# A change to a kernel

A Trainium2 kernel in raw Bass. Each change is traced through the code before it is run; then its result is given, and at the end why.

## The inputs

From the reference program:

~~~python
D_MODEL = 1024
BATCH = 1
SEQ = 256
DEPTH = 2
N_META = 16
BLOCK = 128
SSD_HEADS = 8
SSD_HEAD_DIM = 64
SSD_D = SSD_HEADS * SSD_HEAD_DIM
SSD_GROUPS = 2
SSD_STATE = 64
SSD_CONV = 4
SSD_CONV_DIM = SSD_D + 2 * SSD_GROUPS * SSD_STATE
FOX_HEADS = 4
FOX_HEAD_DIM = 64
FOX_D = FOX_HEADS * FOX_HEAD_DIM
MLA_HEADS = 4
MLA_Q_LORA = 256
MLA_KV_LORA = 128
MLA_NOPE = 64
MLA_ROPE = 32
MLA_V = 64
MLA_D = MLA_HEADS * MLA_V
ROPE_THETA = 10000.0
D_MIX = SSD_D + FOX_D + MLA_D
IN_SIZES = [SSD_D, SSD_CONV_DIM, SSD_HEADS,
            FOX_D, FOX_D, FOX_D, FOX_HEADS,
            MLA_Q_LORA, MLA_KV_LORA, MLA_ROPE]
N_IN = sum(IN_SIZES)
IN_SPLITS = [int(s) for s in np.cumsum(IN_SIZES)[:-1]]
D_FF = 2816
ALPHA = (2 * DEPTH) ** 0.25
BETA = (8 * DEPTH) ** -0.25
EPS = 1e-5
POOL_WIDTH = D_MODEL // 4
FOURIER_WIDTH = D_MODEL // 4
ATTN_WIDTH = D_MODEL // 2
POOL_WINDOWS = (2, 4, 8, 16)
N_POOL_GROUPS = len(POOL_WINDOWS)
POOL_GROUP_DIM = POOL_WIDTH // N_POOL_GROUPS
def setup_inputs(seed=0):
    out = dict(first_inputs(seed))
    for name, value in second_inputs(seed + 1).items():
        if name != "x":
            out[name + "_2"] = value
    return out
def setup_inputs(seed=0):
    import zlib
    import numpy as np
    out = dict(_drawn_inputs(seed))
    spreads = {}
    factors = {'conv_b': 3.887,
     'd_skip': 8.0,
     'ssd_norm_g': 5.646,
     'mla_q_norm_g': 8.0,
     'mla_kv_norm_g': 8.0,
     'lam_k1_2': 5.152,
     'lam_k2_2': 8.0}
    for name, (base, spread) in spreads.items():
        noise = np.random.default_rng([zlib.crc32(name.encode()), seed]).standard_normal(out[name].shape)
        drawn = base * np.exp(spread * noise) if base else spread * noise
        out[name] = __import__('jax').numpy.asarray(drawn.astype(out[name].dtype))
    for name, factor in factors.items():
        out[name] = (out[name] * factor).astype(out[name].dtype)
    return out
~~~

## The kernel

This version passes the check below. Parts that the changes do not touch are left out, as marked.

~~~python
from contextlib import ExitStack
import numpy as np
import concourse.bass as bass
from concourse import mybir
F32 = mybir.dt.float32
F32R = mybir.dt.float32r
ALU = mybir.AluOpType
ACT = mybir.ActivationFunctionType
AX_X = mybir.AxisListType.X
P = 128
D = 1024
KD = D // P
DEPTH = 2
SEQ = 256
N_META = 16
T1 = SEQ + N_META
T2 = SEQ
# ... lines 18 to 24 left out
W_NARROW = KD * P
W_WIDE = HALF_F * P
IN1, IN2, OUTB = 20, 16, 8
UP_PAIRS, DOWN_PAIRS = NF, KD
FFN_PAIRS = UP_PAIRS + DOWN_PAIRS
# ... lines 30 to 37 stand in the diff
SSD_HEADS, FOX_HEADS, MLA_HEADS, HD, ROPE = 8, 4, 4, 64, 32
CONV = 4
# ... lines 40 to 47 left out
TRI = [0, 272, 416]
# ... lines 49 to 55 left out
S_W = sum(KEYS)
# ... lines 57 to 65 left out
P2 = {}
# ... lines 67 to 69 left out
    P2[_name] = _n
    _n += _w
P2_W = _n
PRM_W = max(P1_W, P2_W)
ATT_HEADS = 4
# ... lines 75 to 78 left out
CC = {}
# ... lines 80 to 84 left out
    CC[_name] = _n
    _n += _w
CC_W = _n
# ... lines 88 to 113 left out
        for pair in range(4):
            sel[row + pair, pair] = 1.0
        for pair in range(2):
# ... lines 117 to 149 left out
        self.sem, self.per_layer, self.start = sem, per_layer, start
    def at(self, layer, n):
        return layer * self.per_layer + (n + self.start)
def build(nc, hidden0, w_up, w_down, w_in1, w_out1, w_in2, w_out2, prm1, prm2, consts, out):
    with ExitStack() as ctx:
# ... lines 155 to 158 left out
        def signal(name, per_layer, start=0):
            return Signal(sem(name), per_layer, start)
        raw = sb("raw", [P, 2, 2 * W_WIDE])
        w_hi = sb("w_hi", [P, 2, 2 * W_WIDE], F32R)
        w_lo = sb("w_lo", [P, 2, 2 * W_WIDE], F32R)
# ... lines 164 to 168 left out
        rstd = sb("rstd", [P, T1])
        h = sb("h", [P, KD, T1])
        pj = sb("pj", [P, IN1, T1])
# ... lines 172 to 177 left out
        prm = sb("prm", [P, PRM_W])
        cst = sb("cst", [P, CC_W])
        std = sb("std", [P, 2, T1])
        h_sum = sb("h_sum", [P, T1])
        sq_sum = sb("sq_sum", [P, T1])
        neg_mean = sb("neg_mean", [P, T1])
        kept = sb("kept", [P, 2 * KD])
        small = sb("small", [P, 96])
# ... lines 186 to 191 left out
        ps = ctx.enter_context(nc.psum_tensor("ps", [P, 8, 512], F32))
        used = [0]
        def take(*shape):
            n = int(np.prod(shape))
            a = scr[:, used[0]:used[0] + n]
            used[0] += n
            assert used[0] <= SCRATCH
            if len(shape) == 2:
                a = a.rearrange("p (a b) -> p a b", a=shape[0])
            if len(shape) == 3:
                a = a.rearrange("p (a b c) -> p a b c", a=shape[0], b=shape[1])
            return a
        def con(name, w=128, rows=slice(0, P)):
            return cst[rows, CC[name]:CC[name] + w]
        def par(table, name, k=0, w=1, rows=slice(0, P)):
            return prm[rows, table[name] + k:table[name] + k + w]
# ... lines 208 to 210 left out
        xt_hi, xt_lo = chunks(x_hi_all, KD, T2), chunks(x_lo_all, KD, T2)
# ... lines 212 to 214 left out
        squares = [pj[:, 0, :], pj[:, 1, :], std[:, 1, :], silu[:, 0, :], silu[:, 1, :], prod[:, 0, :], prod[:, 1, :],
# ... lines 216 to 225 left out
        ident = con("ident")
# ... lines 227 to 243 left out
        lo_done = sem("lo_done")
        unit_used = sem("unit_used")
        xh_first = sem("xh_first")
        x_ready = sem("x_ready")
# ... lines 248 to 251 left out
        resid_ready = sem("resid_ready")
        mean_ready = sem("mean_ready")
# ... lines 254 to 261 left out
        plain_ready = sem("plain_ready")
        square_mean = sem("square_mean")
# ... lines 264 to 268 left out
        sq_summed = sem("sq_summed")
        ln_sq = sem("ln_sq")
        rms_sq = sem("rms_sq")
        var_ready = sem("var_ready")
        std_ready = sem("std_ready")
# ... lines 274 to 280 left out
        CREDIT, START = 2, 1
# ... lines 282 to 324 left out
        p_ready = signal("p_ready", PAIRS)
        t_ready = signal("t_ready", PAIRS)
# ... lines 327 to 333 stand in the diff
        uv_done = signal("uv_done", 1)
        cosine_ready = signal("cosine_ready", 1)
        f2_ready = signal("f2_ready", 1)
# ... lines 337 to 344 stand in the diff
        nm2_ready = signal("nm2_ready", 4 * ATT_HEADS)
        exp2_done = signal("exp2_done", ATT_HEADS)
        a2_ready = signal("a2_ready", ATT_HEADS)
        t2_ready = signal("t2_ready", ATT_HEADS)
        at2_ready = signal("at2_ready", ATT_HEADS)
        o2_ready = signal("o2_ready", ATT_HEADS)
# ... lines 351 to 380 left out
        cat_hi2 = hid_hi_all[:, 0:KD * T2].rearrange("p (k t) -> p k t", k=KD)
        cat_lo2 = hid_lo_all[:, 0:KD * T2].rearrange("p (k t) -> p k t", k=KD)
# ... lines 383 to 388 left out
        prob2 = take(2, 4, T2)
# ... lines 390 to 400 stand in the diff
                first = k if name == "crossg" else KD + k
                return kept[:, first:first + n]
            return par(P1, name, k, n)
        ROWS = slice(ROW0, P)
        head_rows = lambda hh: slice(64 * (hh % 2), 64 * (hh % 2) + 64)
        amax, nmax, asum, rsum = (small[:, 12 * i:12 * i + 12].rearrange("p (a b) -> p a b", a=3) for i in range(4))
        nmax1, asum1, rsum1 = (small[:, 12 * i:12 * i + 12].rearrange("p (a b) -> p a b", a=4) for i in range(1, 4))
        acoef = small[:, 48:49]
# ... lines 409 to 415 stand in the diff
        SEC2 = {"ffn1": 0, "in": FFN_T, "out": FFN_T + IN2 // 4, "ffn2": FFN_T + IN2 // 4 + OUTB // 4}
# ... lines 417 to 422 left out
        IN_BANKS, PAIR_BANK, T_BANK = 3, 3, 5
# ... lines 424 to 430 stand in the diff
        @block.sync
        def _(sp):
            def load_pair(j, src, width):
                sp.dma_start(raw[:, j, 0:2 * width], src).then_inc(raw_landed[j], 16)
            def section(turn0, n, src, width, next_src, next_width):
                with sp.Fori(0, n - 1) as it:
                    for j in range(2):
                        sp.wait_ge(lo_done, turn0 * 4 + it * 4 + (2 * j + 2))
# ... lines 439 to 457 left out
            def load_part(k0, k1, landed):
                dst = raw[:, 0, 0:2 * W_NARROW].rearrange("p (u w) -> p u w", u=2)[:, :, k0 * P:k1 * P]
# ... lines 460 to 474 left out
            for c, (k0, k1) in enumerate(OUT_PARTS):
                sp.wait_ge(out_ready, c + 1)
                sp.dma_start(out[:, k0:k1, :], pj[:, k0:k1, 0:T2]).then_inc(stored, 16)
            sp.wait_ge(stored, 16 * len(OUT_PARTS))
        @block.tensor
        def _(pe):
            mm = nc.tensor.matmul
            tr = nc.tensor.transpose
            def three(dst, j, cols, xa, xb, first, last):
# ... lines 484 to 495 stand in the diff
            def first_pair(turn, event, bank, T, xs=None, before={}, order=range(KD), ready=x_ready):
                xa, xb = xs or x_of(T)
                pe.wait_ge(lo_done, turn * 4 + 2)
                for n, k in enumerate(order):
                    if n in before:
                        before[n]()
                    pe.wait_ge(ready, event * KD + (n + 1))
# ... lines 503 to 531 left out
            def up(q, turn0, event, T, after_first, before={}, opening=False):
# ... lines 533 to 541 left out
                with pe.Fori(0, (UP_T - 1) // 2) as half:
                    for i in range(4):
                        f, j = half * 4 + (2 + i), i % 2
                        pe.wait_ge(up_free, q * NF + f + (CREDIT - 1))
                        for u in range(2):
                            narrow_unit(turn0 + half * 2 + (1 + i // 2), j, u, ps[:, 2 * j + u, 0:T], T)
            def level_up(q, turn0, norm, T):
                N, xs = T + 2, (plain_hi, plain_lo)
                def unit(turn, j, u):
# ... lines 551 to 557 stand in the diff
                with pe.Fori(0, (UP_T - 1) // 2) as half:
                    for i in range(4):
                        f, j = half * 4 + (2 + i), i % 2
                        pe.wait_ge(up_free, q * NF + f + (CREDIT - 1))
                        for u in range(2):
                            unit(turn0 + half * 2 + (1 + i // 2), j, u)
            def crossing_up(q, turn0, event, norm, T):
# ... lines 565 to 579 stand in the diff
                        for u in range(2):
# ... lines 581 to 598 stand in the diff
                    for j in range(2):
                        pe.wait_ge(resid_ready, resid * KD + it * 2 + (j - 1 + CREDIT))
                        for u in range(2):
                            if isinstance(it, int) and j == 0:
                                pe.wait_ge(hid_ready, q * NF + (u + 1) * HALF_F)
                            pe.wait_ge(lo_done, turn0 * 4 + it * 4 + (2 * j + u + 1))
# ... lines 605 to 619 left out
            def mixer1(l, turn0, event):
                def block(i):
                    if i >= IN_BANKS:
                        pe.wait_ge(proj_scaled.sem, proj_scaled.at(l, i - IN_BANKS + 1))
                    narrow_unit(turn0 + i // 4, (i // 2) % 2, i % 2, ps[:, i % IN_BANKS, 0:N1], N1)
# ... lines 625 to 719 left out
                def att_s(pair):
# ... lines 721 to 730 left out
                    def dst(i, e):
# ... lines 732 to 753 left out
                def att_t(pair):
# ... lines 755 to 761 left out
                    for e in range(2):
                        bank, p = T_BANK + e, prob[:, (2 * pair + e) % 4, :]
# ... lines 764 to 766 left out
                    for e in range(2):
                        bank, p = T_BANK + e, prob[:, (2 * pair + e) % 4, :]
# ... lines 769 to 773 left out
                def att_o(pair):
# ... lines 775 to 795 left out
                    if Q_FIRST[l] == 0:
                        for o, p, hd in heads:
# ... lines 798 to 804 stand in the diff
                block(5)
# ... lines 806 to 842 left out
            def mixer2(l, turn0, event, norm):
                def block(i):
                    if i >= IN_BANKS:
                        pe.wait_ge(proj2_ready.sem, proj2_ready.at(l, i - IN_BANKS + 1))
                    narrow_unit(turn0 + i // 4, (i // 2) % 2, i % 2, ps[:, i % IN_BANKS, 0:T2], T2)
# ... lines 848 to 861 left out
                def fourier_out():
                    pe.wait_ge(f2_ready.sem, f2_ready.at(l, 1))
                    for b in range(2):
                        for k in range(2):
                            c = P2["fourw"] + 256 * k + P * b
                            last = mm(ps[:, 6, 256 * b:256 * b + T2], prm[:, c:c + P], y4[:, k, :],
                                      start=k == 0, stop=k == 1)
# ... lines 869 to 880 stand in the diff
                        pe.wait_ge(nm2_ready.sem, nm2_ready.at(l, 4 * hh))
                    for i in range(2):
                        for j in range(2):
# ... lines 884 to 897 stand in the diff
                        pe.wait_ge(at2_ready.sem, at2_ready.at(l, hh))
                    for i in range(2):
                        for k in range(2):
                            c = 256 * k + P * i
                            last = tr(ps[:, T2_BANK, c:c + P], attn[:, hh % 2, i, P * k:P * k + P], ident)
# ... lines 903 to 922 stand in the diff
                                  start=True, stop=True)
                    last.then_inc(o2_ss.sem, 1)
                first_pair(turn0, event, 0, T2)
# ... lines 926 to 964 stand in the diff
                mm(ps[:, 7, 0:T2], rstd[:, 0:P], rstd[:, 0:T2], start=True, stop=True)
# ... lines 966 to 979 left out
            for l in range(DEPTH):
# ... lines 981 to 988 left out
                pieces = mixer2(l, t0 + SEC2["in"], e0 + 1, l * 3 + 1)
# ... lines 990 to 996 stand in the diff
            def hi_unit(j, u, width):
                c = slice(u * width, (u + 1) * width)
                fn(w_hi[:, j, c], raw[:, j, c], ACT.Copy).then_inc(hi_done, 1)
            def split_hi(turn, j, width, wait_slot=True):
                act.wait_ge(raw_landed[j], turn * 16 + 16)
                if wait_slot:
                    act.wait_ge(unit_used, turn * 4 + (2 * j - 2 + START))
# ... lines 1004 to 1048 left out
            def square(norm, resid, m, T):
                act.wait_ge(resid_ready, resid * KD + (m + 1 + CREDIT))
                if isinstance(m, int):
                    dst, src = pj[:, KD + m, 0:T], h[:, m, T1 - T:T1]
                else:
                    dst, src = pj[:, bass.ds(m + KD, 1), 0:T], h[:, bass.ds(m, 1), T1 - T:T1]
# ... lines 1055 to 1235 left out
                def weights(unit):
                    hi_next(turn0 * 4 + unit)
# ... lines 1238 to 1247 left out
                    fn(row_l[ROWS, :], row_l[ROWS, :], ACT.Ln, bias=con("one", 1, ROWS)).then_inc(rows_ln.sem, 1)
# ... lines 1249 to 1285 left out
                def exps(n_):
                    act.wait_ge(nm_ready.sem, nm_ready.at(l, n_ + 1))
                    s = n_ % 4
                    for i, (t, n) in list(enumerate(QTILES))[Q_FIRST[l]:]:
                        p = prob[0:n, s, S_COL[i]:S_COL[i] + KEYS[i]]
                        last = fn(p, p, ACT.Exp, bias=nmax1[0:n, s, i:i + 1], scale=-1.0, accum_out=asum1[0:n, s, i:i + 1])
                    last.then_inc(exp_done.sem, 1)
# ... lines 1293 to 1403 left out
            def mixer2(l, turn0):
                def weights(unit):
                    turn, j, u = turn0 + unit // 4, (unit // 2) % 2, unit % 2
                    act.wait_ge(raw_landed[j], turn * 16 + 16)
                    act.wait_ge(unit_used, turn0 * 4 + (unit - 3 + START))
                    hi_unit(j, u, W_NARROW)
                def halves(bank):
                    return ps[:, bank, :].rearrange("p (a t) -> p a t", a=2)
# ... lines 1412 to 1414 left out
                def f_tokens():
                    act.wait_ge(pq_done.sem, pq_done.at(l, 1))
                    fn(first_row, ps[:, 6, 510:512], ACT.Copy)
                    fn(pq, ps[:, 5, :].rearrange("p (e d) -> p e d", e=4), ACT.Copy).then_inc(pq_ready.sem, 1)
# ... lines 1419 to 1424 left out
                def fourier_high():
                    act.wait_ge(f3_done.sem, f3_done.at(l, 1))
                    fn(cat_hi2[:, 2:4, :], halves(6), ACT.Copy).then_inc(cat2_hi.sem, 2)
# ... lines 1428 to 1434 stand in the diff
                    for c in range(4):
                        act.wait_ge(nm2_ready.sem, nm2_ready.at(l, 4 * hh + c + 1))
# ... lines 1437 to 1452 stand in the diff
                        .then_inc(o2_sq.sem, 1)
# ... lines 1454 to 1460 left out
                def att_high(hh):
                    act.wait_ge(att_cat.sem, att_cat.at(l, hh + 1))
                    fn(cat_hi2[:, 4 + hh, :], pj[:, Q[hh], 0:T2], ACT.Copy).then_inc(cat2_hi.sem, 1)
                weights(4)
# ... lines 1465 to 1506 stand in the diff
                att_high(3)
            def opening(landed, k0, k1, done, pieces):
                act.wait_ge(landed, 16)
                for u in range(2):
                    fn(first_part(w_hi, u, k0, k1), first_part(raw, u, k0, k1), ACT.Copy).then_inc(done, 1)
                for i in pieces:
                    act.wait_ge(h_in[i], 16)
                    for k in range(*H_PIECES[i]):
                        fn(x_hi[:, k, 0:T1], h[:, k, :], ACT.Copy).then_inc(xh_first, 1)
# ... lines 1516 to 1562 left out
        def _(dve):
# ... lines 1564 to 1576 left out
            def up(q, turn0, T, *last_waits, crossing=False):
                ha, hb = hid_of(T)
                def take(it, j):
                    gate, upb, half = ps[:, 2 * j, :], ps[:, 2 * j + 1, :], prod[:, j, 0:T]
                    dve.wait_ge(unit_used, turn0 * 4 + it * 4 + (2 * j + 1 + START))
                    v.tensor_tensor(silu[:, j, 0:T], gate[:, 0:T], rstd[:, 0:T], ALU.mult).then_inc(gate_ready, 1)
                    dve.wait_ge(unit_used, turn0 * 4 + it * 4 + (2 * j + 2 + START))
                    v.scalar_tensor_tensor(out=half, in0=upb[:, 0:T], scalar=0.5, in1=rstd[:, 0:T],
                                           op0=ALU.mult, op1=ALU.mult).then_inc(up_free, 1)
# ... lines 1586 to 1844 left out
                def scale(k):
                    c = h[:, k, T1 - T:T1]
                    last = v.tensor_tensor(c, c, rstd[:, 0:T], ALU.mult)
                    if k % 2 == 0:
                        dve.drain()
                        last = v.tensor_scalar(c, c, par(P1, "ln3g", k), par(P1, "ln3b", k), ALU.mult, ALU.add)
                    last.then_inc(normed, 1)
# ... lines 1852 to 1900 left out
                    v.tensor_tensor_scan(row_cum[ROWS, :], con("one", 1, ROWS).broadcast_to([P - ROW0, T1]),
                                         row_u[ROWS, :], 0.0, ALU.mult, ALU.add).then_inc(rows_ready.sem, 1)
# ... lines 1903 to 1951 left out
                def scale(i):
                    dve.wait_ge(unit_used, turn0 * 4 + (i + 1 + START))
                    block = ps[:, i % IN_BANKS, :]
                    v.tensor_copy(wblk[:, i:i + 1], block[:, T1:T1 + 1])
                    v.scalar_tensor_tensor(out=pj[:, i, :], in0=neg_mean[:], scalar=block[:, T1 + 1:T1 + 2],
                                           in1=block[:, 0:T1], op0=ALU.mult, op1=ALU.add)
                    dve.drain()
                    v.tensor_tensor(pj[:, i, :], pj[:, i, :], rstd[:], ALU.mult).then_inc(proj_scaled.sem, 1)
                def weights(unit):
                    lo_next(turn0 * 4 + unit)
# ... lines 1962 to 2131 left out
            def mixer2(l, turn0):
# ... lines 2133 to 2147 left out
                def fourier_low():
                    dve.wait_ge(cat2_hi.sem, cat2_hi.at(l, 2))
                    v.tensor_tensor(cat_lo2[:, 2:4, :], ps[:, 6, :].rearrange("p (a t) -> p a t", a=2),
                                    cat_hi2[:, 2:4, :].bitcast(F32), ALU.subtract).then_inc(x_ready, 2)
# ... lines 2152 to 2158 stand in the diff
                    dve.drain()
                    dve.wait_ge(s2_ready.sem, s2_ready.at(l, hh + 1))
                    s = hh % 2
                    for j in range(2):
                        for i in range(2):
                            c = 2 * j + i
                            v.tensor_tensor_reduce(out=prob2[:, s, c, :], in0=ps[:, S2_BANK + j, 256 * i:256 * i + T2],
                                                   in1=alibi[:, hh, i, :], scale=-ATT_SCALE, scalar=3.0e38,
                                                   op0=ALU.add, op1=ALU.min, accum_out=nmax[:, s, c:c + 1])\
                                .then_inc(nm2_ready.sem, 1)
                def difference(hh):
# ... lines 2170 to 2194 left out
                def scale(i):
                    dve.wait_ge(unit_used, turn0 * 4 + (i + 1 + START))
                    at = POOL_PAD if i in (A0, A0 + 1) else 0
                    v.tensor_tensor(pj[:, i, at:at + T2], ps[:, i % IN_BANKS, 0:T2], rstd[:, 0:T2], ALU.mult)\
                        .then_inc(proj2_ready.sem, 1)
                def weights(unit):
                    lo_unit(turn0 + unit // 4, (unit // 2) % 2, unit % 2, W_NARROW)
# ... lines 2202 to 2205 left out
                scale(2)
                weights(5)
# ... lines 2208 to 2257 stand in the diff
            dve.nop().then_inc(up_free, CREDIT)
            dve.nop().then_inc(resid_ready, CREDIT)
            def opening(k0, k1, hi, lo, pieces):
                for u in range(2):
                    dve.wait_ge(hi, u + 1)
                    v.tensor_tensor(first_part(w_lo, u, k0, k1), first_part(raw, u, k0, k1),
                                    first_part(w_hi, u, k0, k1).bitcast(F32), ALU.subtract).then_inc(lo, 1)
# ... lines 2265 to 2320 left out
            for k0, k1 in OUT_PARTS:
                dve.wait_ge(gained, k1)
                part = pj[:, k0:k1, 0:T2]
                v.tensor_tensor(part, part, rstd[:, 0:T2].rearrange("p (a t) -> p a t", a=1).broadcast_to([P, k1 - k0, T2]),
# ... lines 2325 to 2352 stand in the diff
                nc.gpsimd.tensor_tensor(fold[:, 0, :, :], early_half, late_half, ALU.add)
                nc.gpsimd.tensor_tensor(fold[:, 1, :, :], early_half, late_half, ALU.subtract).then_inc(folded.sem, 1)
# ... lines 2355 to 2397 left out
            nc.gpsimd.dma_start(cst[:, 0:CC_FIRST], consts[:, 0:CC_FIRST]).then_inc(consts_in, 16)
            for l in range(DEPTH):
# ... lines 2400 to 2402 left out
                nc.gpsimd.dma_start(prm[:, 0:P1_W], prm1[l]).then_inc(prm_in, 16)
                level_sums(l * 3, T1)
                spread_rows(l)
# ... lines 2406 to 2412 stand in the diff
            for l in range(DEPTH):
                pool.wait_ge(prm_free, l + 1)
                nc.gpsimd.dma_start(prm[:, 0:P2_W], prm2[l]).then_inc(prm_in, 16)
                rms_norm_sums(l * 3 + 1)
# ... lines 2417 to 2423 stand in the diff
def in_pairs(b):
# ... lines 2425 to 2474 left out
        last = l == DEPTH - 1
# ... lines 2476 to 2493 left out
    for hh in range(ATT_HEADS):
# ... lines 2495 to 2518 left out
~~~

## The check

Each version is built for the chip and then run in the instruction-level simulator with its race detector on. The run must end, and the outputs must be finite and agree with the reference within bounds. A version can fail by a data race, a semaphore race, a deadlock, NaN or inf, wrong values, a read of memory that it has not written, or a refusal by the build. The simulator fills memory that was never written with NaN and refuses most reads of bytes that still belong to an earlier tile.

## Change 1, to the kernel above

~~~diff
--- before.py
+++ after.py
@@ -30,8 +30,8 @@
 LAYER1_PAIRS = 2 * FFN_PAIRS + IN1 // 2 + OUTB // 2
 LAYER2_PAIRS = 2 * FFN_PAIRS + IN2 // 2 + OUTB // 2
 PAD_PAIRS = 2
-F0, A0 = 0, 10
-Q, K, V = (2, 4, 6, 8), (3, 5, 7, 9), (12, 13, 14, 15)
+F0, A0, V0 = 4, 10, 12
+Q, K, V = (0, 2, 6, 8), (1, 3, 7, 9), (12, 13, 14, 15)
 CAT_ORDER = (2, 3, 0, 1, 4, 5, 6, 7)
 MISC, CKV, CQ0, XBC0, Z0 = 0, 1, 2, 4, 15
 FQ, FK, FV = (10, 13), (11, 14), (12, 19)
@@ -327,7 +327,7 @@
         pt_ready = signal("pt_ready", PAIRS)
         o_ready = signal("o_ready", PAIRS)
         cat_hi = signal("cat_hi", KD)
-        proj2_ready = signal("proj2_ready", IN2)
+        proj2_ready = signal("proj2_ready", V0)
         folded = signal("folded", 1)
         pq_done = signal("pq_done", 1)
         pq_ready = signal("pq_ready", 1)
@@ -337,8 +337,10 @@
         f3_done = signal("f3_done", 1)
         pm_ready = signal("pm_ready", 1)
         py_done = signal("py_done", 1)
-        v_t = signal("v_t", ATT_HEADS)
-        v_ready = signal("v_ready", ATT_HEADS)
+        rstd_t = signal("rstd_t", 1)
+        rstd_column = signal("rstd_column", 1)
+        v_done = signal("v_done", 2)
+        v_ready = signal("v_ready", 4)
         lam_dot = signal("lam_dot", 1)
         lam_exp = signal("lam_exp", 1)
         s2_ready = signal("s2_ready", ATT_HEADS)
@@ -390,11 +392,12 @@
         attn = take(2, 2, T2)
         used[0] = NF * T1 + KD * T2
         vtok = take(2, 512)
-        attn_t = take(2, 2, T2)
         sqo = take(4, T2)
         poolm = take(2, T2)
         windows = [cst[:, CC["rest"] + 2 * T1 * i:CC["rest"] + 2 * T1 * (i + 1)].rearrange("p (a t) -> p a t", a=2)
                    for i in range(2)]
+        attn_t = cst[:, CC["rest"] + 4 * T1:CC["rest"] + 4 * T1 + 8 * T2].rearrange("p (h k t) -> p h k t", h=ATT_HEADS, k=2)
+        assert CC["rest"] + 4 * T1 + 8 * T2 <= CC_W
         y_squares = scr[:, 14 * T2:22 * T2].rearrange("p (k t) -> p k t", k=KD)
         def plain_par(name, k=0, n=1):
             if name in ("crossg", "crossb"):
@@ -409,7 +412,7 @@
         lam_s, lam_e, neg_lam = small[:, 49:51], small[:, 51:53], small[:, 53:54]
         g_lam = small[:, 54:58]
         rlam = small[:, 58:64].rearrange("p (a b) -> p a b", a=3)
-        first_row = small[:, 88:90]
+        first_row, rstd_tok = small[:, 88:90], small[:, 90:92]
         wcol, wblk = small[:, 64:68], small[:, 68:68 + IN1]
         FFN_T, UP_T, DOWN_T = FFN_PAIRS // 2, UP_PAIRS // 2, DOWN_PAIRS // 2
         SEC1 = {"ffn1": 0, "in": FFN_T, "out": FFN_T + IN1 // 4, "ffn2": FFN_T + IN1 // 4 + OUTB // 4}
@@ -424,7 +427,7 @@
         Y_BANK, YSS_BANK, X_BANK, V_BANK, O_BANK = (3, 4, 2, 5), (0, 2), (5, 6, 7), 7, (7, 7, 7, 1)
         O_SLOT, SSD_SLOT = (0, 1, 2, 7), 3
         OUT1_BANK, OUT2_BANK = 3, 2
-        S2_BANK, T2_BANK, O2_BANK, SS2_BANK = 3, 5, (6, 6, 4, 5), (0, 1)
+        S2_BANK, T2_BANK, O2_BANK, SS2_BANK, POOL_BANK = 3, 5, (6, 6, 4, 5), (1, 0), 7
         alibi = cst[:, CC["after"]:CC["after"] + AL_W].rearrange("p (h i k) -> p h i k", h=ATT_HEADS, i=2)
         assert CC["after"] + AL_W <= CC_FIRST
         block = ctx.enter_context(nc.Block())
@@ -484,12 +487,10 @@
                 mm(dst, w_lo[:, j, cols], xa, start=first, stop=False)
                 mm(dst, w_hi[:, j, cols], xb, start=False, stop=False)
                 return mm(dst, w_hi[:, j, cols], xa, start=False, stop=last)
-            def narrow_unit(turn, j, u, dst, T, xs=None, before={}):
+            def narrow_unit(turn, j, u, dst, T, xs=None):
                 xa, xb = xs or x_of(T)
                 pe.wait_ge(lo_done, turn * 4 + (2 * j + u + 1))
                 for k in range(KD):
-                    if k in before:
-                        before[k]()
                     c = u * W_NARROW + k * P
                     last = three(dst, j, slice(c, c + P), xa[:, k, 0:T], xb[:, k, 0:T], k == 0, k == KD - 1)
                 last.then_inc(unit_used, 1)
@@ -551,7 +552,7 @@
                     narrow_unit(turn, j, u, ps[:, 2 * j + u, 0:N], N, xs)
                 pe.wait_ge(up_free, q * NF + (CREDIT - 1))
                 first_pair(turn0, LEVEL_NORM[norm], 0, N, xs,
-                           {3: lambda: mean(norm, T), 5: lambda: level_variance(norm, T)}, ready=plain_ready)
+                           {2: lambda: mean(norm, T), 5: lambda: level_variance(norm, T)}, ready=plain_ready)
                 pe.wait_ge(up_free, q * NF + CREDIT)
                 for u in range(2):
                     unit(turn0, 1, u)
@@ -565,15 +566,16 @@
                 N, xs = T + 2, (plain_hi, plain_lo)
                 pe.wait_ge(up_free, q * NF + (CREDIT - 1))
                 first_pair(turn0, LEVEL_NORM[norm], 0, N, xs,
-                           {2: lambda: mean(norm, T), 4: lambda: level_variance(norm, T)}, ready=plain_ready)
+                           {1: lambda: mean(norm, T), 3: lambda: level_variance(norm, T)}, ready=plain_ready)
                 pe.wait_ge(up_free, q * NF + CREDIT)
                 for u in range(2):
                     narrow_unit(turn0, 1, u, ps[:, 2 + u, 0:N], N, xs)
                 pe.wait_ge(up_free, q * NF + (CREDIT + 1))
-                first_pair(turn0 + 1, event, 0, T)
+                first_pair(turn0 + 1, event, 0, T, None, {k + 2: lambda k=k: first_square(k) for k in range(KD - 2)})
+                last_squares()
                 pe.wait_ge(up_free, q * NF + (CREDIT + 2))
-                narrow_unit(turn0 + 1, 1, 0, ps[:, 2, 0:T], T, before={3: lambda: rms_mean_square(0)})
-                narrow_unit(turn0 + 1, 1, 1, ps[:, 3, 0:T], T)
+                for u in range(2):
+                    narrow_unit(turn0 + 1, 1, u, ps[:, 2 + u, 0:T], T)
                 with pe.Fori(2, UP_T) as it:
                     for j in range(2):
                         pe.wait_ge(up_free, q * NF + it * 2 + (j - 1 + CREDIT))
@@ -581,18 +583,29 @@
                             narrow_unit(turn0 + it, j, u, ps[:, 2 * j + u, 0:T], T)
             def level_variance(norm, T):
                 pe.wait_ge(sq_summed, norm + 1)
-                mm(ps[:, 7, 0:T], con("onesD"), sq_sum[:, 0:T], start=True, stop=True).then_inc(square_mean, 1)
+                mm(ps[:, 7, 0:T], con("onesD"), sq_sum[:, 0:T], start=True, stop=False)
+                pe.wait_ge(ln_sq, norm * KD + KD)
+                mm(ps[:, 7, 0:T], con("onesD"), squares[KD - 1][:, 0:T], start=False, stop=True).then_inc(square_mean, 1)
             def mean(norm, T):
                 pe.wait_ge(h_summed, norm + 1)
-                mm(ps[:, 6, 0:T], con("onesD"), h_sum[:, 0:T], start=True, stop=True).then_inc(mean_ready, 1)
+                mm(ps[:, 6, 0:T], con("onesD"), h_sum[:, 0:T], start=True, stop=False)
+                pe.wait_ge(resid_ready, norm * KD + (KD + CREDIT))
+                mm(ps[:, 6, 0:T], con("onesD"), h[:, KD - 1, T1 - T:T1], start=False, stop=True).then_inc(mean_ready, 1)
+            def mean_square(sums, last_square, n_squares, T):
+                pe.wait_ge(sq_summed, sums)
+                mm(ps[:, 7, 0:T], con("onesD"), sq_sum[:, 0:T], start=True, stop=False)
+                pe.wait_ge(last_square, n_squares)
+                mm(ps[:, 7, 0:T], con("onesD"), pj[:, 2 * KD - 1, 0:T], start=False, stop=True).then_inc(var_ready, 1)
             def rms_mean_square(norm):
-                pe.wait_ge(sq_summed, norm + 3 * DEPTH + 1)
-                mm(ps[:, 7, 0:T2], con("onesD"), sq_sum[:, 0:T2], start=True, stop=True).then_inc(var_ready, 1)
-            def last_mean_square():
-                pe.wait_ge(sq_summed, 6 * DEPTH + 1)
-                mm(ps[:, 7, 0:T2], con("onesD"), sq_sum[:, 0:T2], start=True, stop=False)
-                pe.wait_ge(rms_sq, (3 * DEPTH + 1) * KD)
-                mm(ps[:, 7, 0:T2], con("onesD"), pj[:, 2 * KD - 1, 0:T2], start=False, stop=True).then_inc(var_ready, 1)
+                mean_square(norm + 3 * DEPTH, rms_sq, norm * KD + KD, T2)
+            def first_square(k):
+                pe.wait_ge(rms_sq, k + 1)
+                last = mm(ps[:, 7, 0:T2], con("onesD"), y_squares[:, k, :], start=k == 0, stop=k == KD - 1)
+                if k == KD - 1:
+                    last.then_inc(var_ready, 1)
+            def last_squares():
+                for k in range(KD - 2, KD):
+                    first_square(k)
             def down(q, turn0, resid, T):
                 ha, hb = hid_of(T)
                 def turn(it):
@@ -798,7 +811,7 @@
                             last = mm(o[:, 0:N_META], v[0:N_META, 0, hd], p[0:N_META, PT_META:PT_END1], start=True, stop=True)
                     last.then_inc(o_ready.sem, 1)
                 first_pair(turn0, event, 0, N1, None,
-                           {3: lambda: mean(l * 3, T1), 5: lambda: level_variance(l * 3, T1)})
+                           {2: lambda: mean(l * 3, T1), 4: lambda: level_variance(l * 3, T1)})
                 blocks(2, 4)
                 rotary_key()
                 latent_sums()
@@ -869,12 +882,38 @@
                     last.then_inc(f3_done.sem, 1)
                 def pool_out():
                     pe.wait_ge(pm_ready.sem, pm_ready.at(l, 1))
-                    pe.wait_ge(proj2_ready.sem, proj2_ready.at(l, 14))
                     for g in range(4):
                         c = P2["poolw"] + 64 * (g // 2)
-                        last = mm(ps[head_rows(g), 1, 256 * (g // 2):256 * (g // 2) + T2], prm[head_rows(g), c:c + 64],
+                        last = mm(ps[head_rows(g), POOL_BANK, 256 * (g // 2):256 * (g // 2) + T2], prm[head_rows(g), c:c + 64],
                                   poolm[head_rows(g), g // 2, :], start=True, stop=True)
                     last.then_inc(py_done.sem, 1)
+                def rstd_columns():
+                    pe.wait_ge(std_ready, norm + (3 * DEPTH + 1))
+                    for i in range(2):
+                        last = mm(ps[:, 6, 508 + i:509 + i], rstd[0:1, P * i:P * i + P], con("one", 1, slice(0, 1)),
+                                  start=True, stop=True)
+                    last.then_inc(rstd_t.sem, 1)
+                def value_tokens(pair, i):
+                    n = V0 + 2 * pair
+                    turn, j, bank = turn0 + n // 4, (n // 2) % 2, (n + i) % IN_BANKS
+                    if pair == 0:
+                        pe.wait_ge(proj2_ready.sem, proj2_ready.at(l, V0 - 2 + i))
+                    elif i == 0:
+                        pe.wait_ge(proj2_ready.sem, proj2_ready.at(l, V0))
+                    else:
+                        pe.wait_ge(v_ready.sem, v_ready.at(l, 1))
+                    pe.wait_ge(lo_done, turn * 4 + (2 * j + 2))
+                    both_hi, both_lo = (w[:, j, 0:2 * W_NARROW].rearrange("p (u w) -> p u w", u=2) for w in (w_hi, w_lo))
+                    dst, t = ps[:, bank, 0:256], slice(P * i, P * i + P)
+                    for k in range(KD):
+                        c = slice(k * P, k * P + P)
+                        mm(dst, xt_hi[:, k, t], both_lo[:, :, c], start=k == 0, stop=False)
+                        mm(dst, xt_lo[:, k, t], both_hi[:, :, c], start=False, stop=False)
+                        last = mm(dst, xt_hi[:, k, t], both_hi[:, :, c], start=False, stop=k == KD - 1)
+                    if i == 0:
+                        last.then_inc(v_done.sem, 1)
+                    else:
+                        last.then_inc(unit_used, 2)
                 def att_s(hh):
                     pe.wait_ge(proj2_ready.sem, proj2_ready.at(l, K[hh] + 1))
                     if hh > 0:
@@ -884,14 +923,6 @@
                             last = mm(ps[:, S2_BANK + j, 256 * i:256 * i + T2], pj[head_rows(j), Q[hh], P * i:P * i + P],
                                       pj[head_rows(j), K[hh], 0:T2], start=True, stop=True)
                     last.then_inc(s2_ready.sem, 1)
-                def v_transposes(hh):
-                    pe.wait_ge(proj2_ready.sem, proj2_ready.at(l, V[hh] + 1))
-                    if hh >= 1:
-                        pe.wait_ge(v_ready.sem, v_ready.at(l, hh))
-                    for i in range(2):
-                        c = 256 * (hh % 2) + P * i
-                        last = tr(ps[:, 7, c:c + P], pj[:, V[hh], P * i:P * i + P], ident)
-                    last.then_inc(v_t.sem, 1)
                 def att_t(hh):
                     pe.wait_ge(a2_ready.sem, a2_ready.at(l, hh + 1))
                     if hh > 0:
@@ -903,20 +934,17 @@
                     last.then_inc(t2_ready.sem, 1)
                 def att_o(hh):
                     pe.wait_ge(at2_ready.sem, at2_ready.at(l, hh + 1))
-                    pe.wait_ge(v_ready.sem, v_ready.at(l, hh + 1))
+                    pe.wait_ge(v_ready.sem, v_ready.at(l, 2 * (hh // 2) + 2))
                     if hh == 0:
                         pe.wait_ge(x_ready, (event + 1) * KD + 2)
                     if hh == 2:
                         pe.wait_ge(nm2_ready.sem, nm2_ready.at(l, 4 * ATT_HEADS))
                     dst = ps[:, O2_BANK[hh], 256 * (hh % 2):256 * (hh % 2) + T2]
                     for k in range(2):
-                        last = mm(dst, vtok[:, k, P * hh:P * hh + P], attn_t[:, hh % 2, k, :], start=k == 0, stop=k == 1)
+                        last = mm(dst, vtok[:, k, P * hh:P * hh + P], attn_t[:, hh, k, :], start=k == 0, stop=k == 1)
                     last.then_inc(o2_ready.sem, 1)
                 def mean_squares(pair):
-                    if pair == 0:
-                        pe.wait_ge(proj2_ready.sem, proj2_ready.at(l, IN2))
-                    else:
-                        pe.wait_ge(x_ready, (event + 1) * KD + 4)
+                    pe.wait_ge(v_ready.sem, v_ready.at(l, 4))
                     for hh in (2 * pair, 2 * pair + 1):
                         pe.wait_ge(o2_sq.sem, o2_sq.at(l, hh + 1))
                         last = mm(ps[:, SS2_BANK[pair], 256 * (hh % 2):256 * (hh % 2) + T2], con("ones128"), sqo[:, hh, :],
@@ -926,39 +954,36 @@
                 rms_mean_square(norm)
                 block(2)
                 block(3)
+                rstd_columns()
+                att_s(0)
                 block(4)
+                block(5)
+                att_s(1)
+                block(6)
                 feature_sums()
-                block(5)
-                att_s(0)
-                block(6)
+                block(7)
                 token_sums()
-                block(7)
-                att_s(1)
+                att_t(0)
                 block(8)
+                att_s(2)
                 block(9)
-                att_t(0)
-                att_s(2)
+                att_t(1)
                 block(10)
                 fourier_out()
+                att_s(3)
                 block(11)
-                att_s(3)
-                block(12)
-                att_t(1)
-                block(13)
-                v_transposes(0)
-                block(14)
+                value_tokens(0, 0)
                 att_t(2)
+                value_tokens(0, 1)
+                att_t(3)
+                value_tokens(1, 0)
                 att_o(0)
-                v_transposes(1)
-                block(15)
+                att_o(1)
+                value_tokens(1, 1)
                 pool_out()
-                att_o(1)
-                v_transposes(2)
-                att_t(3)
-                def later_heads():
-                    att_o(2)
-                    mean_squares(0)
-                return {1: lambda: v_transposes(3), 2: later_heads, 3: lambda: att_o(3), 4: lambda: mean_squares(1)}
+                mean_squares(0)
+                pe.wait_ge(nm2_ready.sem, nm2_ready.at(l, 4 * ATT_HEADS))
+                return {1: lambda: att_o(2), 2: lambda: att_o(3), 4: lambda: mean_squares(1)}
             pe.nop().then_inc(unit_used, START)
             pe.wait_ge(ones_set, 1)
             for n in range(CLOCK_STEPS):
@@ -990,7 +1015,7 @@
                 out_proj(t0 + SEC2["out"], e0 + 2, r0 + 1, T2, (cat_hi2, cat_lo2), OUT2_BANK, pieces, CAT_ORDER)
                 up(q + 1, t0 + SEC2["ffn2"], e0 + 3, T2, lambda: rms_mean_square(l * 3 + 2))
                 down(q + 1, t0 + SEC2["ffn2"] + UP_T, r0 + 2, T2)
-            last_mean_square()
+            rms_mean_square(3 * DEPTH)
         @block.scalar
         def _(act):
             fn = nc.scalar.activation
@@ -1428,7 +1453,7 @@
                 def pool_high():
                     act.wait_ge(py_done.sem, py_done.at(l, 1))
                     for b in range(2):
-                        fn(cat_hi2[:, b, :], ps[:, 1, 256 * b:256 * b + T2], ACT.Identity, scale=par(P2, "pscale", b))\
+                        fn(cat_hi2[:, b, :], ps[:, POOL_BANK, 256 * b:256 * b + T2], ACT.Identity, scale=par(P2, "pscale", b))\
                             .then_inc(cat2_hi.sem, 1)
                 def exps(hh):
                     s = hh % 2
@@ -1437,16 +1462,20 @@
                         p = prob2[:, s, c, :]
                         last = fn(p, p, ACT.Exp, bias=nmax[:, s, c:c + 1], scale=-1.0, accum_out=asum[:, s, c:c + 1])
                     last.then_inc(exp2_done.sem, 1)
-                def v_tokens(hh):
-                    act.wait_ge(v_t.sem, v_t.at(l, hh + 1))
-                    c = 256 * (hh % 2)
-                    fn(vtok[:, :, P * hh:P * hh + P], ps[:, 7, c:c + 256].rearrange("p (i d) -> p i d", i=2), ACT.Copy)\
-                        .then_inc(v_ready.sem, 1)
+                def rstd_columns():
+                    act.wait_ge(rstd_t.sem, rstd_t.at(l, 1))
+                    fn(rstd_tok, ps[:, 6, 508:510], ACT.Copy).then_inc(rstd_column.sem, 1)
+                def value_tokens(pair, i):
+                    if i == 0:
+                        act.wait_ge(v_done.sem, v_done.at(l, pair + 1))
+                    else:
+                        act.wait_ge(unit_used, turn0 * 4 + (V0 + 2 * pair + 2 + START))
+                    act.wait_ge(rstd_column.sem, rstd_column.at(l, 1))
+                    fn(vtok[:, i, 256 * pair:256 * pair + 256], ps[:, (V0 + 2 * pair + i) % IN_BANKS, 0:256], ACT.Identity,
+                       scale=rstd_tok[:, i:i + 1]).then_inc(v_ready.sem, 1)
                 def at_copy(hh):
                     act.wait_ge(t2_ready.sem, t2_ready.at(l, hh + 1))
-                    if hh >= 2:
-                        act.wait_ge(o2_ready.sem, o2_ready.at(l, hh - 1))
-                    fn(attn_t[:, hh % 2, :, :], halves(T2_BANK), ACT.Copy).then_inc(at2_ready.sem, 1)
+                    fn(attn_t[:, hh, :, :], halves(T2_BANK), ACT.Copy).then_inc(at2_ready.sem, 1)
                 def square_o(hh):
                     act.wait_ge(o2_ready.sem, o2_ready.at(l, max(hh, 1) + 1))
                     fn(sqo[:, hh, :], ps[:, O2_BANK[hh], 256 * (hh % 2):256 * (hh % 2) + T2], ACT.Square)\
@@ -1465,42 +1494,43 @@
                 lambda_exp()
                 weights(5)
                 weights(6)
+                rstd_columns()
                 weights(7)
-                f_tokens()
+                exps(0)
                 weights(8)
                 weights(9)
+                exps(1)
+                f_tokens()
+                weights(10)
                 cosine_sums()
-                exps(0)
-                weights(10)
                 weights(11)
-                exps(1)
+                at_copy(0)
                 weights(12)
-                at_copy(0)
                 exps(2)
                 weights(13)
+                at_copy(1)
                 fourier_high()
                 weights(14)
                 exps(3)
                 weights(15)
-                at_copy(1)
+                value_tokens(0, 0)
+                at_copy(2)
+                value_tokens(0, 1)
                 weights(16)
-                v_tokens(0)
                 weights(17)
-                at_copy(2)
-                v_tokens(1)
-                weights(18)
-                pool_high()
+                at_copy(3)
+                value_tokens(1, 0)
                 square_o(0)
                 square_o(1)
-                v_tokens(2)
-                weights(19)
-                at_copy(3)
-                v_tokens(3)
-                square_o(2)
+                value_tokens(1, 1)
+                pool_high()
                 rstd_o((0, 1))
+                weights(18)
                 att_high(0)
                 att_high(1)
+                square_o(2)
                 square_o(3)
+                weights(19)
                 rstd_o((2,))
                 rstd_o((3,))
                 att_high(2)
@@ -2152,7 +2182,7 @@
                 def pool_low():
                     dve.wait_ge(cat2_hi.sem, cat2_hi.at(l, 4))
                     for b in range(2):
-                        v.scalar_tensor_tensor(out=cat_lo2[:, b, :], in0=ps[:, 1, 256 * b:256 * b + T2],
+                        v.scalar_tensor_tensor(out=cat_lo2[:, b, :], in0=ps[:, POOL_BANK, 256 * b:256 * b + T2],
                                                scalar=par(P2, "pscale", b), in1=cat_hi2[:, b, :].bitcast(F32),
                                                op0=ALU.mult, op1=ALU.subtract).then_inc(x_ready, 1)
                 def maxima(hh):
@@ -2208,50 +2238,46 @@
                 lambda_sum()
                 scale(3)
                 weights(6)
+                maxima(0)
                 scale(4)
                 weights(7)
                 scale(5)
                 weights(8)
-                maxima(0)
+                maxima(1)
                 scale(6)
                 weights(9)
+                difference(0)
                 scale(7)
                 weights(10)
                 mirrored_sums()
-                difference(0)
                 scale(8)
                 weights(11)
-                maxima(1)
+                maxima(2)
                 scale(9)
                 weights(12)
-                maxima(2)
+                difference(1)
                 scale(10)
                 weights(13)
-                difference(1)
+                maxima(3)
                 scale(11)
                 fourier_low()
                 weights(14)
-                maxima(3)
-                scale(12)
+                difference(2)
                 weights(15)
-                difference(2)
-                scale(13)
+                difference(3)
                 weights(16)
-                difference(3)
-                scale(14)
                 weights(17)
-                scale(15)
-                weights(18)
                 pool_low()
-                weights(19)
                 norm_o(0)
                 norm_o(1)
                 att_low(0)
                 att_low(1)
+                weights(18)
                 norm_o(2)
                 norm_o(3)
                 att_low(2)
                 att_low(3)
+                weights(19)
             v.memset(rstd[:], 1.0).then_inc(ones_set, 1)
             v.memset(small[:], 1.0)
             v.memset(decays[:, :, TRI[2]:S_W], 0.0)
@@ -2325,28 +2351,28 @@
                                 ALU.mult).then_inc(out_ready, 1)
         @block.gpsimd
         def _(pool):
-            def square_sums(chunk, norm, n_chunks=KD):
-                for k in range(1, n_chunks):
-                    pool.wait_ge(rms_sq, norm * KD + (k + 1))
-                    last = nc.gpsimd.tensor_tensor(sq_sum[:, 0:T2], chunk(0) if k == 1 else sq_sum[:, 0:T2], chunk(k), ALU.add)
-                    if k < n_chunks - 1:
+            def sum_chunks(dst, chunk, ready, before, done, T):
+                for k in range(1, KD - 1):
+                    pool.wait_ge(ready, before + (k + 1))
+                    last = nc.gpsimd.tensor_tensor(dst[:, 0:T], chunk(0) if k == 1 else dst[:, 0:T], chunk(k), ALU.add)
+                    if k < KD - 2:
                         pool.drain()
-                last.then_inc(sq_summed, 1)
+                last.then_inc(done, 1)
             def level_sums(norm, T):
-                for k in range(1, KD):
+                for k in range(1, KD - 1):
                     pool.wait_ge(resid_ready, norm * KD + (k + 1 + CREDIT))
                     one = nc.gpsimd.tensor_tensor(h_sum[:, 0:T], h[:, 0, T1 - T:T1] if k == 1 else h_sum[:, 0:T],
                                                   h[:, k, T1 - T:T1], ALU.add)
-                    if k == KD - 1:
+                    if k == KD - 2:
                         one.then_inc(h_summed, 1)
                     pool.wait_ge(ln_sq, norm * KD + (k + 1))
                     two = nc.gpsimd.tensor_tensor(sq_sum[:, 0:T], squares[0][:, 0:T] if k == 1 else sq_sum[:, 0:T],
                                                   squares[k][:, 0:T], ALU.add)
-                    if k < KD - 1:
+                    if k < KD - 2:
                         pool.drain()
                 two.then_inc(sq_summed, 1)
-            def rms_norm_sums(norm, n_chunks=KD):
-                square_sums(lambda k: pj[:, KD + k, 0:T2], norm, n_chunks)
+            def rms_norm_sums(norm):
+                sum_chunks(sq_sum, lambda k: pj[:, KD + k, 0:T2], rms_sq, norm * KD, sq_summed, T2)
             def fold_tokens(l):
                 pool.wait_ge(proj2_ready.sem, proj2_ready.at(l, F0 + 2))
                 early_half, late_half = pj[:, F0:F0 + 2, 1:P + 1], pj[:, F0:F0 + 2, T2 - 1:P - 1:-1]
@@ -2406,7 +2432,7 @@
                 residual(l)
                 level_sums(l * 3 + 1, T)
                 level_sums(l * 3 + 2, T)
-            square_sums(lambda k: y_squares[:, k, :], 0)
+            pool.wait_ge(rms_sq, KD)
             for n, (dst, src, w) in enumerate(CONST_PARTS):
                 pool.wait_ge(hid_ready, 2 * DEPTH * NF + CONST_PAIR + CONST_STEP * n)
                 nc.gpsimd.dma_start(cst[:, dst:dst + w], consts[:, src:src + w]).then_inc(consts_in, 16)
@@ -2417,7 +2443,7 @@
                 fold_tokens(l)
                 window_means(l)
                 rms_norm_sums(l * 3 + 2)
-                rms_norm_sums(l * 3 + 3, KD if l < DEPTH - 1 else KD - 1)
+                rms_norm_sums(l * 3 + 3)
 def blocks_of(w, n_chunks):
     k, n = w.shape
     return w.reshape(n_chunks, P, n // P, P).transpose(2, 1, 0, 3).reshape(n // P, P, n_chunks * P)
~~~

### Trace

1. Hunks in order.
 - `F0` 0→4, `Q`, `K` and new `V0 = 12`: pj block numbers.
 - `proj2_ready` counts 12 per layer. `v_t` goes; `rstd_t`, `rstd_column`, `v_done` (2) and `v_ready` (4) are defined.
 - `attn_t` moves from scratch to `cst`, with four head slots. `rstd_tok` is small[90:92].
 - `SS2_BANK` becomes (1, 0); `POOL_BANK` is 7.
 - `narrow_unit` loses `before`; level and crossing hooks move earlier.
 - Mean and variance take their eighth chunk by matmul (banks 6 and 7). The crossing sums eight `y_squares` in bank 7.
 - V blocks 12–15 are projected directly into token layout (banks 0, 1, 2, 0).
 - Schedules of PE, ACT and DVE are reordered; Pool sums stop at chunk 6.

2. Sum counts. Pool's `range(1, KD - 1)` adds chunks 0..6 and signals at k=6. `mean` adds `h[:, KD - 1]` after `resid_ready` norm*8+8+CREDIT; `level_variance` adds `squares[7]` after `ln_sq` norm*8+8. All eight chunks are counted once. The crossing no longer bumps `sq_summed`, which stands at 6 after phase 1. `rms_mean_square(1)` waits for 1+6=7, the first phase-2 sum; the final norm 6 waits for 12, the sixth. `rms_sq` for norm 6 waits for 56, since norm 0 is the y squares. The counts agree.

3. Is the late operand still intact? `squares[7]` and pj[15] are read by PE before `square_mean` and `var_ready`. Pj[8] to pj[11] are rescaled only with the resulting rstd, and pj[15] is no longer written by `scale`. The eighth `squares` entry stands on a left-out line, but the normal consumer chain passes through `square_mean`.

4. Crossing. Keys 2..7 run `first_square(0..5)`, then `last_squares` runs 6 and 7. Bank 7 starts at k=0 and stops at k=7, while bank 0 accumulates separately. Could k=0 overwrite bank 7 while the level variance is read? It waits for `rms_sq` 1, a square of y, and y depends on that variance. Closed. ACT's placement of these squares is left out; PE still needs all x chunks in the same pair.

5. rstd columns. PE waits for `std_ready`, whose name suggests only the square root. Does it read rstd before it is made? `block(3)` precedes it and waits for `proj2_ready` 1, made by `scale(0)`, which itself reads `rstd[:, 0:T2]`. rstd has been produced by then. The operands are [1,128] and [1,1] at partition 0, output [128,1]; legal. The row of "one" at partition 0 is set on a left-out line.

6. Bank 6: ACT copies 508:510, and PE later writes 510:512 in `feature_sums`. A collision would be a fault on bank and quadrant, as the Trainium skill's PSUM page says. `fold_tokens` waits for `proj2_ready` 6, `scale(5)`, which follows DVE `weights(7)`, which needs ACT's hi of unit 7, issued behind `rstd_columns`. ACT is strict FIFO by the TensorE page. The fold matmuls are thus behind the copy, assuming `feature_sums` consumes `folded` on its left-out lines. Closed on that basis.

7. Value matmuls. For pair 0, n=12: j=0, `lo_done` turn*4+2 covers units 12 and 13. Banks are 0 and 1; waits 10 and 11 mean scales 9 and 10 have read them. For pair 1, n=14: j=1, bank 2 after `scale(11)`, then bank 0 after `v_ready` 1. lhsT is x [128, 128 tokens], rhs [128, 2, 128], output [128, 256], which fits one bank. The three products mirror `three`. ACT scales each token row by `rstd_tok[:, i:i+1]` and writes vtok columns 256*pair; head hh is at 128*hh. Correct.

8. Unit counts. `unit_used` relative to turn0*4 is 13 after block 11 (START 1), 15 after pair 0, 17 after pair 1. ACT `weights(16)` waits for 14, met only by 15, so slot 12 is free; `weights(18)` waits for 16, met by 17. ACT's value waits are 12+2+1=15 and 14+2+1=17. They agree.

9. Deadlock walk.
 - Early: DVE `maxima(0)` needs `att_s(0)`, issued after block 3, needing scale 1. `feature_sums` after block 6 needs scale 5, which needs block 5 and w7.
 - ACT `f_tokens` follows exps(1), from `maxima(1)`, from `att_s(1)` after block 5. `token_sums` after block 7 then has its `pq_ready`.
 - Middle: `att_t(0)` needs difference(0), from exps(0). `att_s(2)` needs scale 7, printed before w10. `att_t(1)` needs w12 on ACT, which needs block 8 and `at_copy(0)`; both are issued earlier.
 - `fourier_out` needs the cosine and mirrored sums, ahead of DVE scale 8. `att_s(3)` needs scale 9. DVE maxima(3) follows it.
 - Late: value(0,0) needs w13; `att_t(2)` needs difference(2); `att_t(3)` needs `at_copy(2)`, placed before ACT's value(0,1). value(1,0) needs w15. `att_o(0)` needs v_ready 2 and `fourier_low`. value(1,1) needs v_ready 1. No circle appears.

10. One reordering: difference(0) now precedes `mirrored_sums`, so `att_t(0)` in bank 5 may run before the uv sums are read. Bank 5 held pq, already copied before `pq_ready`. Which bank `token_sums` writes is left out; bank 5 would be a fault, banks 6 or 7 would not. It cannot be settled from the printed lines.

11. Output stage. `pool_out` takes bank 7: its variance was read before rstd existed, and any earlier Fourier use is over by `f2_ready`. `mean_squares(0)` bank 1 and (1) bank 0 follow `v_ready` 4, so all value reads are done; bank 2 for the output projection too. `nm2_ready` 16 guards banks 3 and 4 before `first_pair`. ACT square_o(0) waits for o2_ready 2, so bank 6 is not shared with a write. `att_o(2)` then runs at hook 1, and square_o(2) after att_high(1); DVE norm_o(0) and (1) need only rstd_o((0, 1)). This progresses.

12. `attn_t` gets one slot per head, so dropping the `o2_ready` wait within a layer is sound; layer 1's at_copy(0) follows layer 0's att_o(3) by the whole layer. Its `cst` range starts at rest+1088, just past the windows, and ends 2048 later, with a builder assert. CC widths and `CONST_PARTS` are left out, so overlap with a still-live constant is not seen. small[90:92] lies past wblk (68+20=88) and first_row.

13. Weighing: no printed line yields a fault. The riskiest new access is PE reading `rstd` in `rstd_columns`, closed by `block(3)` waiting for `proj2_ready` 1. Residual risks are the uv bank of step 10, which would be a data race, and the hidden constant layout. The forecast is a pass.

Verdict before the run: it passes the check (chance of passing: 75 in 100).

### Result

The version passed the check. It also gave the right result on a Trainium2 chip.

## Why change 1 passed

A near version deadlocked:

~~~text
DeadlockException: Deadlock detected!
simulate(): machine quiescent with 27 timeline(s) still parked — deadlock:
  core 0 I-11262: parked on SemWait { wait: SyncWait { sync_type: semaphore, id: 219, ant_name: Some("o2_ready"), wait_mode: sem_ge_imm, wait_value: Some(1), wait_reg: None }, receive_overhead_ns: 8 }
  core 0 I-14378: parked on SemWait { wait: SyncWait { sync_type: semaphore, id: 113, ant_name: Some("hi_done"), wait_mode: sem_ge_imm, wait_value: Some(373), wait_reg: None }, receive_overhead_ns: 7 }
[cut]
~~~

From that version to this one:

~~~diff
--- before.py
+++ after.py
@@ -328,5 +328,5 @@
         o_ready = signal("o_ready", PAIRS)
         cat_hi = signal("cat_hi", KD)
-        proj2_ready = signal("proj2_ready", IN2)
+        proj2_ready = signal("proj2_ready", V0)
         folded = signal("folded", 1)
         pq_done = signal("pq_done", 1)
@@ -393,9 +393,10 @@
         used[0] = NF * T1 + KD * T2
         vtok = take(2, 512)
-        attn_t = take(2, 2, T2)
         sqo = take(4, T2)
         poolm = take(2, T2)
         windows = [cst[:, CC["rest"] + 2 * T1 * i:CC["rest"] + 2 * T1 * (i + 1)].rearrange("p (a t) -> p a t", a=2)
                    for i in range(2)]
+        attn_t = cst[:, CC["rest"] + 4 * T1:CC["rest"] + 4 * T1 + 8 * T2].rearrange("p (h k t) -> p h k t", h=ATT_HEADS, k=2)
+        assert CC["rest"] + 4 * T1 + 8 * T2 <= CC_W
         y_squares = scr[:, 14 * T2:22 * T2].rearrange("p (k t) -> p k t", k=KD)
         def plain_par(name, k=0, n=1):
@@ -941,5 +942,5 @@
                     dst = ps[:, O2_BANK[hh], 256 * (hh % 2):256 * (hh % 2) + T2]
                     for k in range(2):
-                        last = mm(dst, vtok[:, k, P * hh:P * hh + P], attn_t[:, hh % 2, k, :], start=k == 0, stop=k == 1)
+                        last = mm(dst, vtok[:, k, P * hh:P * hh + P], attn_t[:, hh, k, :], start=k == 0, stop=k == 1)
                     last.then_inc(o2_ready.sem, 1)
                 def mean_squares(pair):
@@ -1475,7 +1476,5 @@
                 def at_copy(hh):
                     act.wait_ge(t2_ready.sem, t2_ready.at(l, hh + 1))
-                    if hh >= 2:
-                        act.wait_ge(o2_ready.sem, o2_ready.at(l, hh - 1))
-                    fn(attn_t[:, hh % 2, :, :], halves(T2_BANK), ACT.Copy).then_inc(at2_ready.sem, 1)
+                    fn(attn_t[:, hh, :, :], halves(T2_BANK), ACT.Copy).then_inc(at2_ready.sem, 1)
                 def square_o(hh):
                     act.wait_ge(o2_ready.sem, o2_ready.at(l, max(hh, 1) + 1))
~~~

The pass holds most narrowly at the transposed attention tiles. PE issues `att_t(2)`, `value_tokens(0, 1)`, `att_t(3)`, `value_tokens(1, 0)` and only then `att_o(0)`. ACT issues `at_copy(2)` before `value_tokens(0, 1)` and `weights(16)`. With `attn_t[:, hh, :, :]` each head has its own slot, so `at_copy` waits only for `t2_ready`.

The near version kept two slots, `attn_t[:, hh % 2, :, :]`, so head 2 had to wait for `o2_ready` until head 0's slot had been read. For layer 0 that wait is `o2_ready.at(0, 1)`, value 1: exactly the value of the parked I-11262. `att_o(0)` stands behind `att_t(3)`. The wait under `if hh > 0:` in `att_t` is printed with the kernel, `pe.wait_ge(at2_ready.sem, at2_ready.at(l, hh))`: in layer 0 `att_t(3)` waits for 3, whose third increment is `at_copy(2)`'s, which closes the circle ACT, PE, ACT. The parked `hi_done` wait fits DVE waiting for a weight unit that ACT issues behind `at_copy(2)`; the message names no engine, so this is likely.

The diff also mends a second fault: the near version counted `proj2_ready` by `IN2`, 16 per layer, while `scale` increments it only 12 times. Layer 0's waits are the same either way, but in layer 1 `block(3)` would have waited for 17, which blocks 0 to 2 cannot supply. The parked `o2_ready` value of 1 belongs to layer 0, so this fault had not yet been reached.

The deciding rule comes from the code: a wait must not need an increment queued behind work that itself needs the waiter. The Trainium skill's PSUM page states that the ScalarE queue is strict FIFO, so ACT cannot pass the stuck copy.

The trace in hindsight. The forecast was right. Step 9 decided it: `att_t(3)` needs `at_copy(2)`, "placed before ACT's value(0,1)"; step 12 gave the support, one slot per head, "so dropping the `o2_ready` wait within a layer is sound". The pass settles, for the simulator, step 10's doubt about the bank of the uv sums and step 12's about the constant layout. Left-out lines also carried step 6 (`feature_sums` consuming `folded`), step 3's eighth `squares` entry, and step 11's claims on earlier Fourier use of bank 7 and on `norm_o`. The chip's right result is a separate run.

To carry over. When a reordering moves the first reader of a two-slot buffer behind the producer of a later slot, follow the slot-reuse wait through both engines' queues; one slot per item removes that wait if the space is free.
